# A change to a kernel

A Trainium2 kernel in raw Bass. Each change is traced through the code before it is run; then its result is given, and at the end why.

## The inputs

From the reference program:

~~~python
D_MODEL = 1024
BATCH = 1
SEQ = 256
DEPTH = 2
PLE_DIM = 256
D_FF = 2752
M_HEADS = 4
M_HEAD_DIM = 256
M_WIDTH = M_HEADS * M_HEAD_DIM
M_CHUNK = 64
CONV_K = 4
A_Q_HEADS = 16
A_KV_HEADS = 4
A_HEAD_DIM = 64
A_GROUP = A_Q_HEADS // A_KV_HEADS
A_WIDTH = A_Q_HEADS * A_HEAD_DIM
A_KV_WIDTH = A_KV_HEADS * A_HEAD_DIM
WINDOW = 128
A_BLOCK = 128
EPS = 1e-6
N_IN = 4 * M_WIDTH + 2 * M_HEADS + A_WIDTH + 2 * A_KV_WIDTH + 2 * D_MODEL
D_MIX = D_MODEL
A_DIM = D_MIX // 4
A_GROUPS = 4
A_CHUNK = 128
B_HEAD_DIM = 128
B_DIM = D_MIX // 2
B_HEADS = B_DIM // B_HEAD_DIM
B_CONV = 4
B_CHUNK = 64
C_HEAD_DIM = 64
C_DIM = D_MIX - A_DIM - B_DIM
C_HEADS = C_DIM // C_HEAD_DIM
C_CONFIGS = ((128, 1), (512, 4), (2048, 16))
C_QBLOCK = 128
ROPE_THETA = 10000.0
IN_SIZES = (A_DIM, A_DIM, 3 * B_DIM, B_DIM, B_HEADS, B_HEADS, C_DIM, C_DIM, C_DIM)
D_IN = sum(IN_SIZES)
D_FF_2 = ((8 * D_MODEL // 3 + 127) // 128) * 128
N_EXPERTS = 8
TOP_K = 2
N_DENSE = (DEPTH + 1) // 2
def setup_inputs(seed=0):
    out = dict(first_inputs(seed))
    for name, value in second_inputs(seed + 1).items():
        if name != "x":
            out[name + "_2"] = value
    return out
def setup_inputs(seed=0):
    import zlib
    import numpy as np
    out = dict(_drawn_inputs(seed))
    spreads = {}
    factors = {'ffn1_norm': 2.697,
     'm_conv_b': 8.0,
     'm_igate_b': 46.714,
     'm_out_norm': 3.387,
     'a_q_norm': 8.0,
     'a_k_norm': 6.312,
     'a_sinks': 31.293,
     'ple_norm': 4.234,
     'a_ln_g_2': 26.464,
     'a_ln_b_2': 25.271,
     'a_bs_2': 22.019,
     'b_norm_g_2': 7.558}
    for name, (base, spread) in spreads.items():
        noise = np.random.default_rng([zlib.crc32(name.encode()), seed]).standard_normal(out[name].shape)
        drawn = base * np.exp(spread * noise) if base else spread * noise
        out[name] = __import__('jax').numpy.asarray(drawn.astype(out[name].dtype))
    for name, factor in factors.items():
        out[name] = (out[name] * factor).astype(out[name].dtype)
    return out
~~~

## The kernel

This version passes the check below. Parts that the changes do not touch are left out, as marked.

~~~python
from contextlib import ExitStack, contextmanager
import numpy as np
import concourse.bass as bass
from concourse import mybir
F32 = mybir.dt.float32
F32R = mybir.dt.float32r
U32 = mybir.dt.uint32
ALU = mybir.AluOpType
ACT = mybir.ActivationFunctionType
AX = mybir.AxisListType
P = 128
T = 256
D = 1024
KT = D // P
# ... lines 15 to 19 left out
SLAB = 2048
RAW = 3
SPLIT = 3
WIDE = 256
CHUNKS = 11
# ... lines 25 to 28 left out
B_HEADS = 4
EXPERTS = 8
# ... lines 31 to 43 stand in the diff
    return [(name, at, "rows", 2 * P * j) for j in range(count)]
QK0, V0, O0, I0, AQ0, AK0, AV0, GM0, GA0 = 0, 2048, 3072, 4096, 4104, 5128, 5384, 5640, 6664
# ... lines 46 to 60 left out
    for first in (AV1, AU1, CQ1, CK1, CV1, Z1, Z1 + WIDE):
# ... lines 62 to 64 left out
        s += ffn_stream([("ffn_w_gate_2", "ffn_w_up_2", "ffn_w_down_2", (0,))])
    return s
# ... lines 67 to 72 stand in the diff
        if k < STEPS:
            out += [(k // CHUNKS, 3 * (k % CHUNKS)), (k // CHUNKS, 3 * (k % CHUNKS) + 1)]
# ... lines 75 to 78 left out
    at, n = {}, 0
# ... lines 80 to 88 left out
SMALL_W = KT * GATES
# ... lines 90 to 106 left out
    one = np.zeros((P, N_CONST), np.float32)
# ... lines 108 to 143 left out
class Count:
# ... lines 145 to 147 left out
        self.block = 0
    def get(self, key):
        return self.n.get(key, 0)
    def add(self, key, k=1):
        self.n[key] = self.get(key) + k
        return self.n[key]
    def at(self, name, value):
        assert value > 0, name
        return value
    def next(self, name, k=1):
        return self.at(name, self.add(("seen", name), k))
    def one(self, name):
        self.add(("made", name))
        return 1
    def own(self, name):
        return self.at(name, self.get(("made", name)))
# ... lines 164 to 170 left out
    def align(self):
# ... lines 172 to 178 stand in the diff
gate_abs gate_ln rows_ready conv_done qk_ready sqa_ready an_ready
# ... lines 180 to 186 stand in the diff
    order = expert_slabs() if layers2 == LAYERS else []
    n_slabs = n_dense + len(order)
    PAR, n_par = param_columns()
    ctx = ExitStack()
    with ctx:
        def sb(name, width, dt=F32):
            return ctx.enter_context(nc.sbuf_tensor(name, [P, width], dt))
        def ps(name, banks):
            return ctx.enter_context(nc.psum_tensor(name, [P, banks, 512], F32))
        S = {name: ctx.enter_context(nc.semaphore(name)) for name in SEMS}
        raw = sb("raw", RAW * SLAB)
        wh = sb("wh", SPLIT * SLAB, F32R)
        wl = sb("wl", SPLIT * SLAB, F32R)
        ht = sb("ht", 2 * D)
        U = sb("U", 2 * D)
# ... lines 202 to 205 left out
        swh = sb("swh", SMALL_W, F32R)
        swl = sb("swl", SMALL_W, F32R)
# ... lines 208 to 214 left out
        acc = ps("acc", 4)
        actb = ps("actb", 2)
        dveb = ps("dveb", 2)
# ... lines 218 to 220 left out
        ht3 = ht[:, :].rearrange("p (b d) -> p b d", b=2)
        u3 = U[:, :].rearrange("p (b d) -> p b d", b=2)
        gain3 = gain[:, :].rearrange("p (s d) -> p s d", s=2)
        x2v = x2[:, :].rearrange("p (s k t) -> p s k t", s=2, k=KT)
        x2mv = x2m[:, :].rearrange("p (s k t) -> p s k t", s=2, k=KT)
        h2v = x2m[:, 0:2048].rearrange("p (b s k t) -> p b s k t", b=2, s=2, k=2)
        psv = x2m[:, 2048:3072].rearrange("p (s k t) -> p s k t", s=2, k=2)
        ss, rinv_t, mv_t, st_t, dev = nrm[:, 0:2], nrm[:, 2:4], nrm[:, 4:8], nrm[:, 8:32], nrm[:, 32:34]
        def piece(t3, b, dh):
            return t3[:, b, dh * 512:(dh + 1) * 512]
        def asf(ap):
            return ap.bitcast(F32)
        def c1(name, rows=P, first=0, width=None):
            o, w = CONST[name]
            return con[0:rows, o + first:o + first + (width or w)]
# ... lines 236 to 239 left out
        def cut(width, at=None):
            o = off[0] if at is None else at
            if at is None:
                off[0] += width
            assert o + width <= MIXW, (o, width)
            return mix[:, o:o + width]
# ... lines 246 to 292 left out
        comb = cut(96, at=17840)
# ... lines 294 to 302 left out
        scb2 = BC
# ... lines 304 to 310 stand in the diff
        yb = cut(2 * D, at=12672)
        perm = cut(32, at=11136)
        ids = ctx.enter_context(nc.sbuf_tensor("ids", [P, EXPERTS], U32))
        ixb = ctx.enter_context(nc.sbuf_tensor("ixb", [P, 16], U32))
        SCB, PTB, SMALL, SIL, HF, CACC, QKC = ([a, b] for a, b in (
            (scb, scb2), (ptb, ptb2), (small, small2), (sil, sil2), (hf, hf2), (cacc, cacc2), (qkc, qkvc)))
        def t2(name, first=0, width=None):
# ... lines 318 to 322 left out
        block = ctx.enter_context(nc.Block())
        @block.sync
        def _(sp):
# ... lines 326 to 328 left out
            raw3 = raw[:, :].rearrange("p (r f) -> p r f", r=RAW)
            for r in range(RAW):
                sp.dma_start(raw3[:, r, :], stream[r]).then_inc(S[f"slab_in{r}"], 16)
            def load(n, r):
                sp.wait_ge(S["lo_done"], n - RAW + 1)
                sp.dma_start(raw3[:, r, :], stream[n]).then_inc(S[f"slab_in{r}"], 16)
            turns = n_dense // RAW
            with sp.Fori(1, turns) as i:
                for r in range(RAW):
                    load(i * RAW + r, r)
            for n in range(turns * RAW, n_dense):
# ... lines 340 to 353 stand in the diff
            nc.gpsimd.memset(eps[:, 0:1], EPS)
            nc.gpsimd.memset(eps[:, 1:2], EPS_LN).then_inc(S["setup_done"], 1)
        @block.tensor
        def _(pe):
            c = Count(pe, n_dense)
            owner = {}
            def mm(out, lhs, rhs, start, stop):
                return pe.matmul(out, lhs, rhs, start=start, stop=stop, skip_group_check=True)
            def mm3(out, lh, ll, rh, rl, start, stop):
                mm(out, lh, rh, start, False)
                mm(out, lh, rl, False, False)
                return mm(out, ll, rh, False, stop)
            def unit(who, freed_by):
                k = c.get(who + "_unit")
                c.add(who + "_unit")
                if (who, k % 2) in owner:
                    name, v = owner[who, k % 2]
                    pe.wait_ge(S[name], c.at(name, v))
                owner[who, k % 2] = (freed_by, c.add(("frees", freed_by)))
                return bank_of[who][:, k % 2, :]
# ... lines 374 to 401 left out
            def by_tokens(bank, x, k, b, w, first, width, start, stop):
                h, l = w
                xh, xl = x[:, 0, k, b * P:(b + 1) * P], x[:, 1, k, b * P:(b + 1) * P]
                mm(bank, xh, h[:, first:first + width], start, False)
                mm(bank, xh, l[:, first:first + width], False, False)
                return mm(bank, xl, h[:, first:first + width], False, stop)
# ... lines 408 to 429 left out
            def ffn(chunks):
                c.align()
                def gate_up(k):
                    w = [slab(), None]
                    for b in range(2):
                        bank = unit("act", "h_mul")
                        for i in range(KT):
                            if k == 0 and i % 4 == 0:
                                pe.wait_ge(S["x2_ready"], c.next("x2_ready"))
                            if b == 0 and i == 4:
                                w[1] = slab()
                            m = by_tokens(bank, x2v, i, b, w[i // 4], i % 4 * 512, 512, i == 0, i == KT - 1)
                            if b == 1 and i == 3:
                                m.then_inc(S["slab_used"], 1)
                        m.then_inc(S["slab_used" if b else "g_full"], 1)
                def turn(k):
                    bank = unit("dve", "h_ready")
                    for b in range(2):
                        pe.wait_ge(S["h_mul"], c.next("h_mul"))
                        o = (k % 2) * 512 + b * T
                        for f in range(2):
                            m = pe.transpose(bank[:, f * T + b * P:f * T + (b + 1) * P],
                                             HF[c.block][:, o + f * P:o + (f + 1) * P], c1("ident"))
                    m.then_inc(S["t_full"], 1)
# ... lines 454 to 465 stand in the diff
                def gate_up(k):
# ... lines 467 to 480 left out
                def turn(k):
                    nb = BLOCKS[k // CHUNKS]
                    bank = unit("dve", "h_ready")
                    for b in range(nb):
                        pe.wait_ge(S["h_mul"], c.next("h_mul"))
                        o = (k % 2) * 512 + b * T
                        for f in range(2):
                            m = pe.transpose(bank[:, f * T + b * P:f * T + (b + 1) * P],
                                             HF[c.block][:, o + f * P:o + (f + 1) * P], c1("ident"))
                    m.then_inc(S["t_full"], 1)
                def down(k):
# ... lines 492 to 518 stand in the diff
                    for b in range(BLOCKS[i]):
                        for t in range(2):
# ... lines 521 to 554 stand in the diff
                for k in range(KT):
# ... lines 556 to 558 left out
                m.then_inc(S["dve_full"], 1)
# ... lines 560 to 702 left out
            def layer2(l):
# ... lines 704 to 829 left out
                else:
                    ffn(CHUNKS)
                    turn_tokens(ht3)
# ... lines 833 to 842 stand in the diff
                bank = unit("dve", "dve_free")
                sel = comb[:, 16:32]
# ... lines 845 to 848 left out
                mm(bank[:, 16:24], ones[:, 0:P], sel[:, 8:16], False, True).then_inc(S["dve_full"], 1)
# ... lines 850 to 860 left out
        def _(act):
            c = Count(act, n_dense)
# ... lines 863 to 874 stand in the diff
                return n
# ... lines 876 to 884 left out
            def x_hi(b):
# ... lines 886 to 905 left out
            def bank_in(full=None):
                k = c.get("act_unit")
                c.add("act_unit")
                if full is None:
                    act.wait_ge(S["act_full"], c.next("act_full"))
                else:
                    act.wait_ge(S["slab_used"], c.at("slab_used", full + 1))
                return actb[:, k % 2, :]
# ... lines 914 to 918 left out
            def norm_std(scale=1.0 / D, e=0):
                s = stdbuf()
                go(s[:, 0:T], bank_in()[:, 0:T], ACT.Sqrt, bias=eps[:, e:e + 1], scale=scale).then_inc(S["std_ready"], c.one("std_ready"))
            def ffn(chunks, scaled, beside=None):
                c.align()
# ... lines 924 to 953 stand in the diff
                    k = c.add("dve_unit") - 1
                    act.wait_ge(S["t_full"], c.next("t_full"))
# ... lines 956 to 970 stand in the diff
                        act.wait_ge(S["g_full"], c.next("g_full"))
                    else:
                        act.wait_ge(S["slab_used"], c.at("slab_used", full))
                    if k >= 2:
                        act.wait_ge(S["h_mul"], c.at("h_mul", made[0] + muls(k - 2) + min(b, BLOCKS[(k - 2) // CHUNKS] - 1) + 1))
                    o = (k % 2) * 512 + b * T
                    go(SIL[c.block][:, o:o + T], actb[:, u % 2, 0:T],
                       ACT.Silu).then_inc(S["sil_ready"], c.one("sil_ready"))
                def muls(k):
                    return sum(BLOCKS[j // CHUNKS] for j in range(k))
                c.align()
                made = [c.get(("seen", "h_mul"))]
# ... lines 983 to 989 stand in the diff
                    i = k // CHUNKS
                    if k < STEPS and BLOCKS[i] == 2:
# ... lines 992 to 1001 left out
                    if 1 <= k <= STEPS:
                        u = c.add("dve_unit") - 1
                        w = BLOCKS[(k - 1) // CHUNKS] * P
# ... lines 1005 to 1010 stand in the diff
                    if k >= 2 and (k - 2) % CHUNKS == CHUNKS - 1:
                        j = (k - 2) // CHUNKS
                        if j:
                            act.wait_ge(S["sc_full"], c.at("sc_full", 4 * j))
                        for b in range(BLOCKS[j]):
                            for dh in range(2):
                                if 2 * b + dh < 2 * BLOCKS[j] - 1:
                                    act.wait_ge(S["acc_full"], c.next("acc_full"))
                                else:
# ... lines 1020 to 1030 stand in the diff
            def heads_in(dst, tokens=False):
                n = slab()
# ... lines 1033 to 1271 left out
        def _(dve):
            c = Count(dve, n_dense)
            V = nc.vector
# ... lines 1275 to 1283 stand in the diff
                ahead(n + 2)
                return n
            def bank_in(full=None):
                k = c.get("dve_unit")
                c.add("dve_unit")
                if full is None:
                    dve.wait_ge(S["dve_full"], c.next("dve_full"))
                else:
                    dve.wait_ge(S["slab_used"], c.at("slab_used", full + 1))
                return dveb[:, k % 2, :]
# ... lines 1294 to 1298 left out
                V.tensor_copy(hi, src).then_inc(S["dve_step"], c.one("dve_step"))
# ... lines 1300 to 1356 left out
            def layer_norm(turned=True):
# ... lines 1358 to 1360 left out
                for b in range(2):
# ... lines 1362 to 1380 left out
                    for dh in range(2):
                        STT(piece(ht3, b, dh), piece(u3, b, dh), rinv_t[:, b:b + 1], gb[:, dh * 512:(dh + 1) * 512],
                            ALU.mult, ALU.add).then_inc(S["u_ready"], c.one("u_ready"))
                if turned:
                    x_lo(0)
                    x_lo(1)
# ... lines 1387 to 1409 stand in the diff
                    r = ORDER[i]
                    for t in range(2):
# ... lines 1412 to 1446 stand in the diff
                dve.wait_ge(S["dve_step"], c.own("dve_step"))
                ahead(first + 2)
                n = first
                for k in range(STEPS + 2):
                    i = k // CHUNKS
                    if k < STEPS and BLOCKS[i] == 2:
                        mul(k, 0)
                        ahead(n + 3)
                        mul(k, 1)
# ... lines 1456 to 1463 stand in the diff
                    if 1 <= k <= STEPS:
                        u = c.add("dve_unit") - 1
                        w = BLOCKS[(k - 1) // CHUNKS] * P
# ... lines 1467 to 1483 stand in the diff
                dve.wait_ge(S["sc_done"], c.own("sc_done"))
# ... lines 1485 to 1554 left out
                V.tensor_tensor_scan(F, ones[0:4, :], lf, 0.0, ALU.mult, ALU.add).then_inc(S["dve_step"], c.one("dve_step"))
# ... lines 1556 to 1559 left out
                V.tensor_tensor_scan(M, g, g, 0.0, ALU.max, ALU.max).then_inc(S["dve_step"], c.one("dve_step"))
# ... lines 1561 to 1687 left out
                V.tensor_reduce(st[:, 0:4], sc, AX.X, ALU.max).then_inc(S["dve_step"], c.one("dve_step"))
# ... lines 1689 to 1707 left out
                    V.tensor_reduce(st[:, 12:16], sc, AX.X, ALU.add).then_inc(S["dve_step"], c.one("dve_step"))
# ... lines 1709 to 1829 left out
                V.tensor_copy(g4(QD), BC4[:, :, 1, P:T]).then_inc(S["qd_arg"], c.one("qd_arg"))
# ... lines 1831 to 1838 left out
                    V.tensor_copy(c8(Uc, ch), bank_in()).then_inc(S["u_got"], c.one("u_got"))
# ... lines 1840 to 1875 left out
            def norm_gmlp(l):
# ... lines 1877 to 1900 left out
                    last = TT(gmw[:, g * P:(g + 1) * P], gmw[:, g * P:(g + 1) * P], t2("causal"), ALU.mult)
# ... lines 1902 to 1907 stand in the diff
                for tt in range(2):
                    last = V.max(comb[:, 16 + 8 * tt:24 + 8 * tt], lg[:, 8 * tt:8 * tt + 8])
# ... lines 1910 to 1914 left out
                TT(comb[:, 34:36].unsqueeze(2), m[:, :, 1:2], m[:, :, 0:1], ALU.subtract).then_inc(S["top_arg"], c.one("top_arg"))
# ... lines 1916 to 1921 stand in the diff
                V.reciprocal(comb[:, 38:40], comb[:, 36:38]).then_inc(S["dve_step"], c.one("dve_step"))
                dve.wait_ge(S["dve_step"], c.own("dve_step"))
# ... lines 1924 to 1939 stand in the diff
                key, rank, among, wh_is, idf = rt[:, 0:8], rt[:, 8:16], rt[:, 64:128], rt[:, 128:192], rt[:, 16:24]
# ... lines 1941 to 1943 left out
                STT(key, b[:, 16:24], 8.0, c1("iota"), ALU.mult, ALU.subtract).then_inc(S["dve_step"], c.one("dve_step"))
                TT(sel, b[:, 0:16], sel, ALU.mult).then_inc(S["dve_free"], c.one("dve_free"))
# ... lines 1946 to 1948 left out
                V.tensor_reduce(rank, of8(among), AX.X, ALU.add).then_inc(S["dve_step"], c.one("dve_step"))
# ... lines 1950 to 1954 left out
                V.tensor_reduce(idf, of8(among), AX.X, ALU.add).then_inc(S["dve_step"], c.one("dve_step"))
                dve.wait_ge(S["dve_step"], c.own("dve_step"))
                V.tensor_copy(ids[:, :], idf).then_inc(S["eid_ready"], c.one("eid_ready"))
# ... lines 1958 to 1963 left out
                V.tensor_reduce(perm.rearrange("p (s a) -> p s a", s=4), spread, AX.X, ALU.add).then_inc(S["dve_step"], c.one("dve_step"))
# ... lines 1965 to 1988 left out
def _launch(inputs, layers1, layers2, bacc, run):
# ... lines 1990 to 1992 left out
    for n, (name, at, kind, first) in enumerate(plan):
        w = None if kind == "gu" else inputs[name][at]
        if kind == "cols":
            piece = w[:, first:first + WIDE]
            stream[n].reshape(P, KT, WIDE)[:, :, :piece.shape[1]] = piece.reshape(KT, P, -1).transpose(1, 0, 2)
        elif kind == "gu":
            c, s = first
            for j in range(2):
                piece = inputs[name[j]][at][4 * s * P:4 * (s + 1) * P, WIDE * c:WIDE * (c + 1)]
                stream[n].reshape(P, 4, 2, WIDE)[:, :, j, :piece.shape[1]] = piece.reshape(4, P, -1).transpose(1, 0, 2)
        else:
            piece = w[first:first + 2 * P]
# ... lines 2005 to 2008 left out
    for e in range(EXPERTS):
        gate, up, down = (inputs[name][0, e] for name in ("moe_w_gate_2", "moe_w_up_2", "moe_w_down_2"))
        for c in range(CHUNKS):
            for k in range(2):
                for j, w in ((0, gate), (1, up)):
                    piece = w[4 * k * P:4 * (k + 1) * P, WIDE * c:WIDE * (c + 1)]
# ... lines 2015 to 2062 left out
~~~

## The check

Each version is built for the chip and then run in the instruction-level simulator with its race detector on. The run must end, and the outputs must be finite and agree with the reference within bounds. A version can fail by a data race, a semaphore race, a deadlock, NaN or inf, wrong values, a read of memory that it has not written, or a refusal by the build. The simulator fills memory that was never written with NaN and refuses most reads of bytes that still belong to an earlier tile.

## Change 1, to the kernel above

~~~diff
--- before.py
+++ after.py
@@ -31,13 +31,14 @@
 def ffn_stream(parts):
     chunks = [(g, u, d, at, c) for g, u, d, at in parts for c in range(CHUNKS)]
     out = []
-    for i, (g, u, d, at, c) in enumerate(chunks):
-        out += [((g, u), at, "gu", (c, 0)), ((g, u), at, "gu", (c, 1))]
-        if i:
-            _, _, d0, at0, c0 = chunks[i - 1]
-            out.append((d0, at0, "rows", 2 * P * c0))
-    _, _, d0, at0, c0 = chunks[-1]
-    return out + [(d0, at0, "rows", 2 * P * c0)]
+    for k in range(len(chunks) + 2):
+        if k < len(chunks):
+            g, u, _, at, c = chunks[k]
+            out += [((g, u), at, "gu", (c, 0)), ((g, u), at, "gu", (c, 1))]
+        if k >= 2:
+            _, _, d, at, c = chunks[k - 2]
+            out.append((d, at, "rows", 2 * P * c))
+    return out
 def cols(name, at, first, count):
     return [(name, at, "cols", first + WIDE * j) for j in range(count)]
 def rows(name, at, count):
@@ -67,6 +68,7 @@
 ORDER = (0, 3, 1, 4, 2, 5, 6, 7)
 BLOCKS = tuple(2 if 2 * T // (r + 1) > P else 1 for r in ORDER)
 STEPS = EXPERTS * CHUNKS
+TURN, GATHER, SCATTER = 2, 5, 3
 def expert_slabs():
     out = []
     for k in range(STEPS + 2):
@@ -172,7 +174,8 @@
         for who in ("act_unit", "dve_unit"):
             if self.get(who) % 2:
                 self.add(who)
-SEMS = """slab_in0 slab_in1 slab_in2 hi_done lo_done slab_used setup_in setup_done p_in
+SEMS = """slab_in0 slab_in1 slab_in2 hi_done lo_done slab_used expert_in0 expert_in1 expert_in2 expert_in3
+expert_in4 expert_in5 expert_in6 expert_in7 setup_in setup_done p_in
 row_in0 row_in1 var_ready dev_ready sw_in sw_hi sw_ready acc_full g_full t_full u_ready x_hi h_hi ss_ready rinv_ready pr_ready sp_ready ple_mul
 act_step dve_step act_full dve_full act_free dve_free
 sq_ready std_ready std_taken x2_ready resid sil_ready h_mul h_ready
@@ -180,7 +183,7 @@
 arg_ready w_ready s_ready den_ready hm_ready sqm_ready sigo_ready hm_split sg_ready gated x2m_ready
 sc_masked nmx_ready exp_ready p_ready pt_ready ha_ready psplit_ready out_done
 tab_in gmlp_in gv_arg gv_std top_logits col_ready bc_ready dt_arg dt_ready ec_arg ec_ready g_ready xt_ready x_new ml_ready y_ready
-eid_ready sel_ready oh_ready oht_ready y_out sc_full sc_done gelu_ready gv_ready ya_ready yp_ready cqk_ready rope_ready silz_ready qd_arg qd_exp qd_ready rv_ready u_got wt_ready
+eid_ready logits_out sel_ready oh_ready oht_ready y_out sc_full sc_done gelu_ready gv_ready ya_ready yp_ready cqk_ready rope_ready silz_ready qd_arg qd_exp qd_ready rv_ready u_got wt_ready
 st_ready o_ready vn_ready top_arg top_exp comb_ready""".split()
 def build(nc, stream, experts, x_t, p_t, params, rows_w, small_w, const, const2, gmlp_w, out, layers1=LAYERS, layers2=LAYERS):
     n_dense = stream.shape[0]
@@ -304,7 +307,12 @@
         ptb2 = qkvc[:, 0:2048]
         sil2, hf2 = DT, AT
         mx3 = x2m[:, 2048:4096].rearrange("p (s k t) -> p s k t", s=2, k=KT)
-        slots = cut(T, at=2432)
+        slots = cut(T, at=11168)
+        ring = [raw[:, r * SLAB:(r + 1) * SLAB] for r in range(RAW)]
+        ring += [cut(SLAB, at=r * SLAB) for r in range(4)] + [cut(SLAB, at=15744)]
+        RING = len(ring)
+        def raw_at(m):
+            return raw[:, m % RAW * SLAB:(m % RAW + 1) * SLAB] if m < n_dense else ring[(m - n_dense) % RING]
         rt = cut(1024, at=14720)
         oh = cut(512, at=10624)
         oht = cut(1024, at=11648)
@@ -340,14 +348,17 @@
                 load(n, n % RAW)
             if order:
                 sp.wait_ge(S["eid_ready"], 1)
-                eid = [sp.value_load(ids[0:1, r:r + 1], min_val=0, max_val=EXPERTS - 1) for r in ORDER]
                 for j, (i, w) in enumerate(order):
-                    n = n_dense + j
-                    sp.wait_ge(S["lo_done"], n - RAW + 1)
-                    sp.dma_start(raw3[:, n % RAW, :], experts[eid[i], w]).then_inc(S[f"slab_in{n % RAW}"], 16)
-            sp.wait_ge(S["u_ready"], 4 * (4 * layers1 + 2 * layers2 + (1 if layers1 else 0)))
-            sp.dma_start(out, ht3).then_inc(S["out_done"], 16)
-            sp.wait_ge(S["out_done"], 16)
+                    if w == 0:
+                        eid = sp.value_load(ids[0:1, ORDER[i]:ORDER[i] + 1], min_val=0, max_val=EXPERTS - 1)
+                        number = {i: eid} if i == 0 else {i - 1: number[i - 1], i: eid}
+                    sp.wait_ge(S["lo_done"], n_dense + max(j - RING + 1, 0))
+                    sp.dma_start(ring[j % RING], experts[number[i], w]).then_inc(S[f"expert_in{j % RING}"], 16)
+            normed = 4 * (4 * layers1 + 2 * layers2 + (1 if layers1 else 0))
+            for b in range(2):
+                sp.wait_ge(S["u_ready"], normed - 2 + 2 * b)
+                sp.dma_start(out[:, b, :], ht3[:, b, :]).then_inc(S["out_done"], 16)
+            sp.wait_ge(S["out_done"], 32)
         @block.gpsimd
         def _(pool):
             nc.gpsimd.memset(ones[:, :], 1.0)
@@ -454,12 +465,13 @@
                 def down(k):
                     pe.wait_ge(S["h_ready"], c.next("h_ready"))
                     row_tiles(h2v[:, k % 2], 0, k == 0, k == chunks - 1)
-                for k in range(chunks):
-                    gate_up(k)
-                    if k:
-                        down(k - 1)
-                    turn(k)
-                down(chunks - 1)
+                for k in range(chunks + 2):
+                    if k < chunks:
+                        gate_up(k)
+                    if 1 <= k <= chunks:
+                        turn(k - 1)
+                    if k >= 2:
+                        down(k - 2)
             def moe():
                 def source(i):
                     return x2v if i % 2 == 0 else mx3
@@ -492,27 +504,22 @@
                     i = k // CHUNKS
                     pe.wait_ge(S["h_ready"], c.next("h_ready"))
                     w = slab()
+                    if k % CHUNKS == 0 and i:
+                        pe.wait_ge(S["y_out"], c.next("y_out", 2 * BLOCKS[i - 1]))
                     for b in range(BLOCKS[i]):
                         for dh in range(2):
-                            if k % CHUNKS == 0 and i:
-                                pe.wait_ge(S["sc_done"], c.at("sc_done", 4 * (i - 1) + 2 * b + dh + 1))
                             for f in range(2):
                                 m = by_tokens(acc[:, 2 * b + dh, :], h2v[:, k % 2], f, b, w, f * D + dh * 512, 512,
                                               k % CHUNKS == 0 and f == 0, k % CHUNKS == CHUNKS - 1 and f == 1)
                             if k % CHUNKS == CHUNKS - 1 and b * 2 + dh < 2 * BLOCKS[i] - 1:
                                 m.then_inc(S["acc_full"], 1)
                     m.then_inc(S["slab_used"], 1)
-                def scatter(i):
-                    pe.wait_ge(S["y_out"], c.next("y_out", 2 * BLOCKS[i]))
-                    if i:
-                        pe.wait_ge(S["sc_done"], c.at("sc_done", 4 * i))
-                    for t in range(2):
-                        for dh in range(2):
-                            for b in range(BLOCKS[i]):
-                                o = (i % 2) * 512 + b * T + t * P
-                                m = mm(acc[:, 2 * t + dh, :], oht[:, o:o + P], yb[:, b * D + dh * 512:b * D + (dh + 1) * 512],
-                                       b == 0, b == BLOCKS[i] - 1)
-                            m.then_inc(S["sc_full"], 1)
+                def scatter(i, t, dh, bank):
+                    for b in range(BLOCKS[i]):
+                        o = (i % 2) * 512 + b * T + t * P
+                        m = mm(bank, oht[:, o:o + P], yb[:, b * D + dh * 512:b * D + (dh + 1) * 512],
+                               b == 0, b == BLOCKS[i] - 1)
+                    m.then_inc(S["sc_full"], 1)
                 def turn_onehot(i):
                     pe.wait_ge(S["oh_ready"], c.next("oh_ready"))
                     bank = unit("dve", "oht_ready")
@@ -521,34 +528,36 @@
                             m = pe.transpose(bank[:, b * T + t * P:b * T + (t + 1) * P],
                                              oh[:, t * T + b * P:t * T + (b + 1) * P], c1("ident"))
                     m.then_inc(S["t_full"], 1)
-                def gather(i, first, count):
+                def gather(i, g):
                     n = BLOCKS[i] * P
                     per = 512 // n
-                    for g in range(first, first + count):
-                        bank = unit("dve", "x2_ready")
-                        for j in range(per):
-                            for t in range(2):
-                                m = mm(bank[:, j * n:(j + 1) * n], ht3[:, t, (g * per + j) * P:(g * per + j + 1) * P],
-                                       oh[:, t * T:t * T + n], t == 0, t == 1)
-                        m.then_inc(S["t_full"], 1)
+                    bank = unit("dve", "x2_ready")
+                    for j in range(per):
+                        for t in range(2):
+                            m = mm(bank[:, j * n:(j + 1) * n], ht3[:, t, (g * per + j) * P:(g * per + j + 1) * P],
+                                   oh[:, t * T:t * T + n], t == 0, t == 1)
+                    m.then_inc(S["t_full"], 1)
                 turn_onehot(0)
-                gather(0, 0, 2 * BLOCKS[0])
+                for g in range(2 * BLOCKS[0]):
+                    gather(0, g)
                 for k in range(STEPS + 2):
+                    i, at = k // CHUNKS, k % CHUNKS
                     if k < STEPS:
                         gate_up(k)
-                    if k > 2 and (k - 2) % CHUNKS == 0:
-                        scatter((k - 2) // CHUNKS - 1)
                     if 1 <= k <= STEPS:
                         turn(k - 1)
+                    if i + 1 < EXPERTS and GATHER <= at < GATHER + 2 * BLOCKS[i + 1]:
+                        gather(i + 1, at - GATHER)
                     if k >= 2:
                         down(k - 2)
-                    i = k // CHUNKS + 1
-                    if i < EXPERTS and k % CHUNKS == 5:
-                        turn_onehot(i)
-                        gather(i, 0, BLOCKS[i])
-                    if i < EXPERTS and k % CHUNKS == 6:
-                        gather(i, BLOCKS[i], BLOCKS[i])
-                scatter(EXPERTS - 1)
+                    if i + 1 < EXPERTS and at == TURN:
+                        turn_onehot(i + 1)
+                    if 1 <= i < EXPERTS and SCATTER <= at < SCATTER + 4:
+                        scatter(i - 1, (at - SCATTER) // 2, (at - SCATTER) % 2, unit("dve", "sc_done"))
+                pe.wait_ge(S["y_out"], c.next("y_out", 2 * BLOCKS[-1]))
+                for t in range(2):
+                    for dh in range(2):
+                        scatter(EXPERTS - 1, t, dh, unit("dve", "sc_done") if t else acc[:, 2 + dh, :])
             def small_weights(bank):
                 pe.wait_ge(S["sw_ready"], c.next("sw_ready"))
                 pe.wait_ge(S["x2_ready"], c.next("x2_ready", 4))
@@ -833,10 +842,17 @@
             def route():
                 pe.wait_ge(S["sw_ready"], c.next("sw_ready"))
                 pe.wait_ge(S["x2_ready"], c.at("x2_ready", c.get(("seen", "x2_ready")) + 4))
+                bank = unit("dve", "logits_out")
+                for k in range(KT):
+                    o = k * EXPERTS
+                    m = mm3(bank[0:EXPERTS, 0:T], swh[:, o:o + EXPERTS], swl[:, o:o + EXPERTS],
+                            x2v[:, 0, k, :], x2v[:, 1, k, :], k == 0, k == KT - 1)
+                m.then_inc(S["dve_full"], 1)
+                pe.wait_ge(S["logits_out"], c.next("logits_out"))
                 bank = unit("dve", "top_logits")
-                for b in range(2):
-                    for k in range(KT):
-                        m = by_tokens(bank[:, b * 8:b * 8 + 8], x2v, k, b, (swh, swl), 8 * k, 8, k == 0, k == KT - 1)
+                for t in range(2):
+                    m = pe.transpose(bank[:, 8 * t:8 * t + 8], rt[0:EXPERTS, 512 + t * P:512 + (t + 1) * P],
+                                     c1("ident", EXPERTS, 0, EXPERTS))
                 m.then_inc(S["dve_full"], 1)
                 c.add(("seen", "x2_ready"), 4)
                 pe.wait_ge(S["sel_ready"], c.next("sel_ready"))
@@ -863,12 +879,14 @@
             go = nc.scalar.activation
             def ahead(to):
                 for m in c.due(to):
-                    r, d = m % RAW, m % SPLIT
-                    act.wait_ge(S[f"slab_in{r}"], c.at(f"slab_in{r}", 16 * (m // RAW + 1)))
+                    d = m % SPLIT
+                    if m < n_dense:
+                        act.wait_ge(S[f"slab_in{m % RAW}"], 16 * (m // RAW + 1))
+                    else:
+                        act.wait_ge(S[f"expert_in{(m - n_dense) % RING}"], 16 * ((m - n_dense) // RING + 1))
                     if m >= SPLIT:
                         act.wait_ge(S["slab_used"], c.at("slab_used", m - SPLIT + 1))
-                    go(wh[:, d * SLAB:(d + 1) * SLAB], raw[:, r * SLAB:(r + 1) * SLAB],
-                       ACT.Copy).then_inc(S["hi_done"], c.one("hi_done"))
+                    go(wh[:, d * SLAB:(d + 1) * SLAB], raw_at(m), ACT.Copy).then_inc(S["hi_done"], c.one("hi_done"))
             def slab():
                 n = c.slab()
                 ahead(n + 2)
@@ -924,30 +942,34 @@
                 c.add("act_unit", 2 * chunks)
                 ahead(c.get("slab") + 2)
                 made = c.get(("seen", "h_mul"))
-                for k in range(chunks):
-                    n = c.get("slab")
-                    for b in range(2):
-                        if b == 0:
-                            act.wait_ge(S["g_full"], c.next("g_full"))
-                            if scaled and k == 0:
-                                act.wait_ge(S["rinv_ready"], c.next("rinv_ready"))
-                        else:
-                            act.wait_ge(S["slab_used"], c.at("slab_used", n + 2))
-                        if k >= 2:
-                            act.wait_ge(S["h_mul"], c.at("h_mul", made + 2 * (k - 2) + b + 1))
-                        o = (k % 2) * 512 + b * T
-                        go(SIL[c.block][:, o:o + T], actb[:, b, 0:T], ACT.Silu,
-                           scale=rinv_t[:, b:b + 1] if scaled else 1.0).then_inc(S["sil_ready"], c.one("sil_ready"))
-                        ahead(n + 3 + b)
-                    c.add("slab", 3 if k else 2)
-                    act.wait_ge(S["t_full"], c.next("t_full"))
-                    go(h2v[:, k % 2, 0], dveb[:, k % 2, :].rearrange("p (f t) -> p f t", f=2),
-                       ACT.Copy).then_inc(S["h_hi"], c.one("h_hi"))
-                    if k:
-                        ahead(n + 5)
+                n = c.get("slab")
+                c.add("slab", 3 * chunks)
+                for k in range(chunks + 2):
+                    if k < chunks:
+                        for b in range(2):
+                            if b == 0:
+                                act.wait_ge(S["g_full"], c.next("g_full"))
+                                if scaled and k == 0:
+                                    act.wait_ge(S["rinv_ready"], c.next("rinv_ready"))
+                            else:
+                                act.wait_ge(S["slab_used"], c.at("slab_used", n + 2))
+                            if k >= 2:
+                                act.wait_ge(S["h_mul"], c.at("h_mul", made + 2 * (k - 2) + b + 1))
+                            o = (k % 2) * 512 + b * T
+                            go(SIL[c.block][:, o:o + T], actb[:, b, 0:T], ACT.Silu,
+                               scale=rinv_t[:, b:b + 1] if scaled else 1.0).then_inc(S["sil_ready"], c.one("sil_ready"))
+                            ahead(n + 3 + b)
+                        n += 2
+                    if 1 <= k <= chunks:
+                        act.wait_ge(S["t_full"], c.next("t_full"))
+                        go(h2v[:, (k - 1) % 2, 0], dveb[:, (k - 1) % 2, :].rearrange("p (f t) -> p f t", f=2),
+                           ACT.Copy).then_inc(S["h_hi"], c.one("h_hi"))
+                    if k >= 2:
+                        n += 1
+                        if k < chunks:
+                            ahead(n + 2)
                     if beside is not None:
                         beside(k)
-                c.add("slab")
                 c.add(("seen", "h_mul"), 2 * chunks)
             def moe():
                 def oht_copy(i):
@@ -956,15 +978,14 @@
                     n = BLOCKS[i] * T
                     go(oht[:, (i % 2) * 512:(i % 2) * 512 + n], dveb[:, k % 2, 0:n],
                        ACT.Copy).then_inc(S["oht_ready"], c.one("oht_ready"))
-                def slots_hi(i, first, count):
+                def slots_hi(i, g):
                     n = BLOCKS[i] * P
                     per = 512 // n
                     x = x2v if i % 2 == 0 else mx3
-                    for g in range(first, first + count):
-                        k = c.add("dve_unit") - 1
-                        act.wait_ge(S["t_full"], c.next("t_full"))
-                        go(x[:, 0, g * per:(g + 1) * per, 0:n], dveb[:, k % 2, :].rearrange("p (k t) -> p k t", k=per),
-                           ACT.Copy).then_inc(S["x_hi"], c.one("x_hi"))
+                    k = c.add("dve_unit") - 1
+                    act.wait_ge(S["t_full"], c.next("t_full"))
+                    go(x[:, 0, g * per:(g + 1) * per, 0:n], dveb[:, k % 2, :].rearrange("p (k t) -> p k t", k=per),
+                       ACT.Copy).then_inc(S["x_hi"], c.one("x_hi"))
                 def silu(k, b, full):
                     u = c.add("act_unit") - 1
                     if full is None:
@@ -983,7 +1004,8 @@
                 first = c.get("slab")
                 c.slabs = n_slabs
                 oht_copy(0)
-                slots_hi(0, 0, 2 * BLOCKS[0])
+                for g in range(2 * BLOCKS[0]):
+                    slots_hi(0, g)
                 ahead(first + 2)
                 n = first
                 for k in range(STEPS + 2):
@@ -1005,6 +1027,9 @@
                         act.wait_ge(S["t_full"], c.next("t_full"))
                         go(h2v[:, (k - 1) % 2, 0, :, 0:w], dveb[:, u % 2, :].rearrange("p (f t) -> p f t", f=2)[:, :, 0:w],
                            ACT.Copy).then_inc(S["h_hi"], c.one("h_hi"))
+                    at = k % CHUNKS
+                    if i + 1 < EXPERTS and GATHER <= at < GATHER + 2 * BLOCKS[i + 1]:
+                        slots_hi(i + 1, at - GATHER)
                     if k >= 2:
                         n += 1
                         ahead(n + 2)
@@ -1020,11 +1045,10 @@
                                     act.wait_ge(S["slab_used"], c.at("slab_used", n))
                                 go(yb[:, b * D + dh * 512:b * D + (dh + 1) * 512], acc[:, 2 * b + dh, :],
                                    ACT.Copy).then_inc(S["y_out"], c.one("y_out"))
-                    if i + 1 < EXPERTS and k % CHUNKS == 5:
+                    if i + 1 < EXPERTS and at == TURN:
                         oht_copy(i + 1)
-                        slots_hi(i + 1, 0, BLOCKS[i + 1])
-                    if i + 1 < EXPERTS and k % CHUNKS == 6:
-                        slots_hi(i + 1, BLOCKS[i + 1], BLOCKS[i + 1])
+                    if 1 <= i < EXPERTS and SCATTER <= at < SCATTER + 4:
+                        c.add("dve_unit")
             def std512(scale):
                 s = stdbuf()
                 go(s, bank_in(), ACT.Sqrt, bias=eps[:, 0:1], scale=scale).then_inc(S["std_ready"], c.one("std_ready"))
@@ -1275,9 +1299,9 @@
             TT, STT, TS = V.tensor_tensor, V.scalar_tensor_tensor, V.tensor_scalar
             def ahead(to):
                 for m in c.due(to):
-                    r, d = m % RAW * SLAB, m % SPLIT * SLAB
+                    d = m % SPLIT * SLAB
                     dve.wait_ge(S["hi_done"], c.at("hi_done", m + 1))
-                    TT(wl[:, d:d + SLAB], raw[:, r:r + SLAB], asf(wh[:, d:d + SLAB]),
+                    TT(wl[:, d:d + SLAB], raw_at(m), asf(wh[:, d:d + SLAB]),
                        ALU.subtract).then_inc(S["lo_done"], c.one("lo_done"))
             def slab():
                 n = c.slab()
@@ -1387,23 +1411,27 @@
             def ffn(chunks, up_scale, beside=None):
                 c.align()
                 ahead(c.get("slab") + 2)
-                for k in range(chunks):
-                    n = c.get("slab")
-                    for b in range(2):
-                        dve.wait_ge(S["sil_ready"], c.next("sil_ready"))
-                        o = (k % 2) * 512 + b * T
-                        STT(HF[c.block][:, o:o + T], actb[:, b, T:2 * T], up_scale(k, b), SIL[c.block][:, o:o + T],
-                            ALU.mult, ALU.mult).then_inc(S["h_mul"], c.one("h_mul"))
-                        ahead(n + 3 + b)
-                    c.add("slab", 3 if k else 2)
-                    dve.wait_ge(S["h_hi"], c.next("h_hi"))
-                    TT(h2v[:, k % 2, 1], dveb[:, k % 2, :].rearrange("p (f t) -> p f t", f=2),
-                       asf(h2v[:, k % 2, 0]), ALU.subtract).then_inc(S["h_ready"], c.one("h_ready"))
-                    if k:
-                        ahead(n + 5)
+                n = c.get("slab")
+                c.add("slab", 3 * chunks)
+                for k in range(chunks + 2):
+                    if k < chunks:
+                        for b in range(2):
+                            dve.wait_ge(S["sil_ready"], c.next("sil_ready"))
+                            o = (k % 2) * 512 + b * T
+                            STT(HF[c.block][:, o:o + T], actb[:, b, T:2 * T], up_scale(k, b), SIL[c.block][:, o:o + T],
+                                ALU.mult, ALU.mult).then_inc(S["h_mul"], c.one("h_mul"))
+                            ahead(n + 3 + b)
+                        n += 2
+                    if 1 <= k <= chunks:
+                        dve.wait_ge(S["h_hi"], c.next("h_hi"))
+                        TT(h2v[:, (k - 1) % 2, 1], dveb[:, (k - 1) % 2, :].rearrange("p (f t) -> p f t", f=2),
+                           asf(h2v[:, (k - 1) % 2, 0]), ALU.subtract).then_inc(S["h_ready"], c.one("h_ready"))
+                    if k >= 2:
+                        n += 1
+                        if k < chunks:
+                            ahead(n + 2)
                     if beside is not None:
                         beside(k)
-                c.add("slab")
             def moe():
                 def onehot(i):
                     n = BLOCKS[i] * P
@@ -1412,35 +1440,33 @@
                         last = TS(oh[:, t * T:t * T + n], slots[:, 0:n], perm[:, 16 + 8 * t + r:17 + 8 * t + r], None,
                                   ALU.is_equal)
                     last.then_inc(S["oh_ready"], c.one("oh_ready"))
-                def slots_lo(i, first, count):
+                def slots_lo(i, g):
                     n = BLOCKS[i] * P
                     per = 512 // n
                     x = x2v if i % 2 == 0 else mx3
-                    for g in range(first, first + count):
-                        k = c.add("dve_unit") - 1
-                        dve.wait_ge(S["x_hi"], c.next("x_hi"))
-                        TT(x[:, 1, g * per:(g + 1) * per, 0:n], dveb[:, k % 2, :].rearrange("p (k t) -> p k t", k=per),
-                           asf(x[:, 0, g * per:(g + 1) * per, 0:n]), ALU.subtract).then_inc(S["x2_ready"], c.one("x2_ready"))
+                    k = c.add("dve_unit") - 1
+                    dve.wait_ge(S["x_hi"], c.next("x_hi"))
+                    TT(x[:, 1, g * per:(g + 1) * per, 0:n], dveb[:, k % 2, :].rearrange("p (k t) -> p k t", k=per),
+                       asf(x[:, 0, g * per:(g + 1) * per, 0:n]), ALU.subtract).then_inc(S["x2_ready"], c.one("x2_ready"))
                 def mul(k, b):
                     u = c.add("act_unit") - 1
                     dve.wait_ge(S["sil_ready"], c.next("sil_ready"))
                     o = (k % 2) * 512 + b * T
                     TT(HF[c.block][:, o:o + T], actb[:, u % 2, T:2 * T], SIL[c.block][:, o:o + T],
                        ALU.mult).then_inc(S["h_mul"], c.one("h_mul"))
-                def add_up(i):
+                def add_up(i, t, dh, bank):
                     r = ORDER[i]
-                    for t in range(2):
-                        if i:
-                            dve.wait_ge(S["sc_done"], c.own("sc_done"))
-                        for dh in range(2):
-                            dve.wait_ge(S["sc_full"], c.next("sc_full"))
-                            STT(piece(u3, t, dh), acc[:, 2 * t + dh, :], perm[:, 8 * t + r:8 * t + r + 1], piece(u3, t, dh),
-                                ALU.mult, ALU.add).then_inc(S["sc_done"], c.one("sc_done"))
+                    if i:
+                        dve.wait_ge(S["sc_done"], c.at("sc_done", 4 * (i - 1) + 2 * t + dh + 1))
+                    dve.wait_ge(S["sc_full"], c.next("sc_full"))
+                    STT(piece(u3, t, dh), bank, perm[:, 8 * t + r:8 * t + r + 1], piece(u3, t, dh),
+                        ALU.mult, ALU.add).then_inc(S["sc_done"], c.one("sc_done"))
                 first = c.get("slab")
                 c.slabs = n_slabs
                 onehot(0)
                 c.add("dve_unit")
-                slots_lo(0, 0, 2 * BLOCKS[0])
+                for g in range(2 * BLOCKS[0]):
+                    slots_lo(0, g)
                 for t in range(2):
                     last = TS(u3[:, t, :], ht3[:, t, :], ALPHA, None, ALU.mult)
                 last.then_inc(S["dve_step"], c.one("dve_step"))
@@ -1456,8 +1482,6 @@
                     elif k < STEPS:
                         ahead(n + 3)
                         mul(k, 0)
-                    if k > 2 and (k - 2) % CHUNKS == 0:
-                        add_up((k - 2) // CHUNKS - 1)
                     if k < STEPS:
                         ahead(n + 4)
                         n += 2
@@ -1467,17 +1491,24 @@
                         dve.wait_ge(S["h_hi"], c.next("h_hi"))
                         TT(h2v[:, (k - 1) % 2, 1, :, 0:w], dveb[:, u % 2, :].rearrange("p (f t) -> p f t", f=2)[:, :, 0:w],
                            asf(h2v[:, (k - 1) % 2, 0, :, 0:w]), ALU.subtract).then_inc(S["h_ready"], c.one("h_ready"))
+                    at = k % CHUNKS
+                    if i + 1 < EXPERTS and GATHER <= at < GATHER + 2 * BLOCKS[i + 1]:
+                        slots_lo(i + 1, at - GATHER)
                     if k >= 2:
                         n += 1
                         ahead(n + 2)
-                    if i + 1 < EXPERTS and k % CHUNKS == 3:
+                    if i + 1 < EXPERTS and at == TURN - 1:
                         onehot(i + 1)
-                    if i + 1 < EXPERTS and k % CHUNKS == 5:
+                    if i + 1 < EXPERTS and at == TURN:
                         c.add("dve_unit")
-                        slots_lo(i + 1, 0, BLOCKS[i + 1])
-                    if i + 1 < EXPERTS and k % CHUNKS == 6:
-                        slots_lo(i + 1, BLOCKS[i + 1], BLOCKS[i + 1])
-                add_up(EXPERTS - 1)
+                    if 1 <= i < EXPERTS and SCATTER <= at < SCATTER + 4:
+                        u = c.add("dve_unit") - 1
+                        add_up(i - 1, (at - SCATTER) // 2, (at - SCATTER) % 2, dveb[:, u % 2, :])
+                for t in range(2):
+                    for dh in range(2):
+                        if t:
+                            u = c.add("dve_unit") - 1
+                        add_up(EXPERTS - 1, t, dh, dveb[:, u % 2, :] if t else acc[:, 2 + dh, :])
             def last_norm():
                 g = gain_row()
                 gb = gain_row()
@@ -1902,6 +1933,8 @@
                 TT(g2, g2, two(gmw[:, 768:1024]), ALU.add).then_inc(S["gv_ready"], c.one("gv_ready"))
             def route():
                 b = bank_in()
+                V.tensor_copy(rt[0:EXPERTS, 512:512 + T], b[0:EXPERTS, 0:T]).then_inc(S["logits_out"], c.one("logits_out"))
+                b = bank_in()
                 lg = comb[:, 0:16]
                 V.tensor_copy(lg, b[:, 0:16]).then_inc(S["top_logits"], c.one("top_logits"))
                 dve.wait_ge(S["top_logits"], c.own("top_logits"))
@@ -1916,6 +1949,13 @@
                 dve.wait_ge(S["top_arg"], c.own("top_arg"))
                 V.tensor_copy(comb[:, 48:64], ixb[:, :]).then_inc(S["dve_step"], c.one("dve_step"))
                 dve.wait_ge(S["dve_step"], c.own("dve_step"))
+                first, second, sel = comb[:, 64:80], comb[:, 80:96], comb[:, 16:32]
+                for tt in range(2):
+                    TS(first[:, 8 * tt:8 * tt + 8], c1("iota"), comb[:, 48 + 8 * tt:49 + 8 * tt], None, ALU.is_equal)
+                    last = TS(second[:, 8 * tt:8 * tt + 8], c1("iota"), comb[:, 49 + 8 * tt:50 + 8 * tt], None, ALU.is_equal)
+                last.then_inc(S["dve_step"], c.one("dve_step"))
+                dve.wait_ge(S["dve_step"], c.own("dve_step"))
+                TT(sel, first, second, ALU.add).then_inc(S["sel_ready"], c.one("sel_ready"))
                 dve.wait_ge(S["top_exp"], c.next("top_exp"))
                 TS(comb[:, 36:38], comb[:, 32:34], 1.0, None, ALU.add).then_inc(S["dve_step"], c.one("dve_step"))
                 dve.wait_ge(S["dve_step"], c.own("dve_step"))
@@ -1924,16 +1964,14 @@
                 TT(comb[:, 40:42], comb[:, 32:34], comb[:, 38:40], ALU.mult).then_inc(S["dve_step"], c.one("dve_step"))
                 dve.wait_ge(S["dve_step"], c.own("dve_step"))
                 for tt in range(2):
-                    TS(comb[:, 64 + 8 * tt:72 + 8 * tt], c1("iota"), comb[:, 48 + 8 * tt:49 + 8 * tt],
-                       comb[:, 38 + tt:39 + tt], ALU.is_equal, ALU.mult)
-                    last = TS(comb[:, 80 + 8 * tt:88 + 8 * tt], c1("iota"), comb[:, 49 + 8 * tt:50 + 8 * tt],
-                              comb[:, 40 + tt:41 + tt], ALU.is_equal, ALU.mult)
+                    last = TS(first[:, 8 * tt:8 * tt + 8], first[:, 8 * tt:8 * tt + 8], comb[:, 38 + tt:39 + tt], None, ALU.mult)
                 last.then_inc(S["dve_step"], c.one("dve_step"))
                 dve.wait_ge(S["dve_step"], c.own("dve_step"))
-                TT(lg, comb[:, 64:80], comb[:, 80:96], ALU.add).then_inc(S["comb_ready"], c.one("comb_ready"))
+                for tt in range(2):
+                    o = slice(8 * tt, 8 * tt + 8)
+                    last = STT(lg[:, o], second[:, o], comb[:, 40 + tt:41 + tt], first[:, o], ALU.mult, ALU.add)
+                last.then_inc(S["comb_ready"], c.one("comb_ready"))
                 dve.wait_ge(S["comb_ready"], c.own("comb_ready"))
-                sel = comb[:, 16:32]
-                TS(sel, lg, 0.0, None, ALU.is_gt).then_inc(S["sel_ready"], c.one("sel_ready"))
                 V.tensor_tensor_scan(slots, ones[:, :], ones[:, :], 0.0, ALU.mult, ALU.add)
                 dve.wait_ge(S["sel_ready"], c.own("sel_ready"))
                 b = bank_in()
~~~

### Trace

1. Hunks, in order.
- `ffn_stream`: a chunk's down slab now comes two chunks after its gate/up slabs.
- `TURN, GATHER, SCATTER = 2, 5, 3`.
- `SEMS`: adds `expert_in0..7` and `logits_out`.
- Buffers: `slots` moves to 11168. `ring` has 3 raw slots plus mix 0..8192 and 15744..17792, so RING = 8; `raw_at` picks the slot.
- SP: expert loads go through `ring`, ids are loaded at `w == 0`, and `out` is stored in two halves.
- Dense `ffn` on PE, ACT and DVE: lag-two pipeline over `h2v`, `HF`, `SIL`, `dveb`.
- MoE on PE: the `y_out` wait moves into `down`; `scatter` writes dve banks one quarter at a time; `gather` is one group per step; the schedule moves.
- ACT and DVE MoE: matching `slots_hi`/`slots_lo`, `oht_copy`, `add_up` steps.
- Route: logits are computed expert-major, copied to `rt[0:8, 512:768]` and transposed; `sel` is built from two equality masks.

2. Dense stream order. PE takes slabs s, s+1 (k=0), s+2, s+3 (k=1), s+4, s+5 and then s+6 = down(0) (k=2). The new `ffn_stream` emits that same order. ACT at k=2 has n = s+4 and waits `slab_used` for n+2 = s+6, which counts slabs s to s+5, the end of gate_up(2). At the last gate chunk, n ends at s+3·chunks−2 and `ahead(n + 2)` covers both remaining downs. The counts agree.

3. Are the dense buffers reused too early? ACT in trip k writes `h2v[:, (k-1)%2]`, last read by down(k-3). It first waits `t_full` for turn(k-1), which PE issues after down(k-3). The Trainium skill's TensorE page says matmuls complete in program order, so that read is over. `HF` half k%2 was read by turn(k-2), and gate_up(k), which signals `g_full`, follows it on PE. `dveb` reuse goes through `unit("dve", "h_ready")`. These three close. `beside(k)` now also runs for k = chunks and chunks+1; the callbacks are left out and cannot be judged.

4. Expert ring. Slab j goes to `ring[j % 8]` after `lo_done >= n_dense + j - 7`, which means slab j−8 has been subtracted, and that subtraction followed its `hi_done`. ACT waits `16 * (j // 8 + 1)` on that slot's own semaphore, so increments of two loads do not mix. For ids, at k = 11 the entry (1, 0) gives `number = {0, 1}`; the downs (0, 29) and (0, 32) still find key 0. In the printed mix map, perm is 11136..11168, slots 11168..11424, oht from 11648, rt 14720..15744, the ring slot 15744..17792, and comb starts at 17840. No overlap is visible. What else lives in mix 0..8192 is left out.

5. Output halves. `last_norm`, like `layer_norm`, increments `u_ready` with dh innermost, so `normed - 2` follows both pieces of b=0 and `normed` follows b=1. Each store raises `out_done` by 16, and 32 is awaited.

6. Route. DVE copies bank rows 0..8 to `rt[0:8, 512:768]` and increments `logits_out`. PE waits for it before the two transposes, whose operands are [8,128] and an 8×8 identity. `sel` reuses comb 16:32, whose earlier reader increments `top_arg`, awaited by `dve.wait_ge(S["top_arg"], c.own("top_arg"))`. `first` and `second` are awaited through `dve_step` before each use. The closing order is sound in the printed lines.

7. MoE bank order. Per trip PE takes dve units as turn, gather, turn_onehot, scatter. ACT and DVE advance `dve_unit` in that same order, skipping with `c.add` where the other engine consumes. BLOCKS is (2,1,2,1,2,1,1,1). `down(11i)` waits y_out of expert i−1, raised by ACT in trip 11i+1, and PE reaches that wait in trip 11i+2. No cycle appears. `yb` is overwritten for expert j only after `sc_full >= 4 * j`, and the scatters of experts 0..j−1 give exactly 4j.

8. Does `oht` still hold expert i−1 when `scatter(i - 1, ...)` reads it? `oht` has two halves of 512. `oht_copy(i)` writes `oht[:, (i % 2) * 512:...]`, and `scatter` reads `o = (i % 2) * 512 + b * T + t * P`. In block i, `at == TURN` (2) runs `turn_onehot(i + 1)` and `oht_copy(i + 1)`. Only at = 3..6 does `scatter(i - 1, ...)` run. Since i+1 and i−1 have the same parity, they name the same half.

9. By hand with i = 1. At k = 13 PE transposes the one-hot of expert 2 and ACT copies 512 columns to `oht[:, 0:512]`. At k = 14..17 PE runs scatter(0) from `oht[:, 0:512]`, meant to be expert 0's one-hot, which by then is expert 2's. The removed code had scatter(0) at k = 13 (`(k - 2) % CHUNKS == 0`) and the turn for expert 2 at k = 16 (`k % CHUNKS == 5`), so the change reverses the order.

10. Is it a race or an ordered overwrite? The dve units around there are turn_onehot(2) = m (k=13), turn(13) = m+1 and scatter(0,0,0) = m+2 (k=14). Unit m+2 is the same bank as m, whose owner is `oht_ready`, so PE waits for `oht_copy(2)` before the first scatter matmul. The read is therefore ordered after the overwrite on every schedule. `oht_copy(2)` itself overwrites data that no scatter had yet read, so no unordered pair arises; the next write of half 0, `oht_copy(4)` at k = 35, follows a `t_full` that PE raises after scatter(0). The bytes are finite 0/1 data of the wrong expert.

11. Extent. It recurs for i = 1..6: scatter(1) with expert 3, scatter(2) with 4, scatter(3) with 5, scatter(4) with 6 (first 256 columns), scatter(5) with 7. Only experts 6 and 7 in this order scatter correctly. `add_up` multiplies by the true expert's token weights, so tokens routed to expert 0 receive zero or another slot's row.

12. Tail. The last expert uses one block, so acc banks 2 and 3 are free for t = 0, having last served i = 4 whose y_out was awaited. The t = 1 banks record frees 29 and 30 while the real `sc_done` values are 31 and 32. This matters only if a later PE dve unit exists, and `last_norm`'s body is left out.

13. Weighing. The overwrite of `oht` is certain on every schedule and ordered by `oht_ready`, so it should surface as finite wrong outputs. The unseen ring neighbours in mix, the `beside` callbacks and the tail free count are only possible races. The forecast is wrong values.

Verdict before the run: it gives wrong values (chance of passing: 4 in 100).

### Result

The version failed with a data race.

~~~text
PsumBankConflict: PSUM bank conflict (core 0): Activation READ(dveb) and the earlier PE WRITE(dveb) both use PSUM bank 6, partitions 0-31, and nothing orders them: the earlier instruction is PE instruction #10939 and engine Activation is only synchronized with PE instructions through #10935.
Prior Instruction I-14042 :  PE Matmult out=[dt.float32@dveb_set+256:[[1024, 128], [1, 256]]] in=[dt.float32@mix_set+10880:[[17936, 128], [1, 256]], dt.float32@ht_set+1152:[[2048, 128], [1, 128]]] start_tensor_calc=False stop_tensor_calc=True tile_size=(128, 128) tile_position=(0, 0)  update:S[t_full]++1
Current Instruction I-21777 : ACT Activation wait:S[t_full]>=104 out=[dt.float32@mix_set+11648:[[17936, 128], [1, 512]]] in=[dt.float32@dveb_set:[[1024, 128], [1, 512]], 0, 1, 0] func=ActivationFunctionType.Copy  update:S[oht_ready]++1
~~~

## Trying a fix

ACT's 512-column copy to `mix_set+11648` awaits `t_full` 104 and reads bank 6, `dveb` bank 0. It is `oht_copy(0)`: PE #10939, with inputs `mix_set+10880` and `ht_set+1152`, is the last matmul of `gather(0, 0)`, and ACT is synchronized only through #10935, likely the end of `turn_onehot(0)`. So PE put the one-hot in bank 1 and the gather in bank 0. The added `unit("dve", "logits_out")` and its `bank_in()` flip the parity on PE and DVE; ACT's `moe` calls `c.align()`, theirs do not. All three must align there, which needs no hidden ACT count. Two more slips: steps 8 to 10's `oht` overwrite needs every scatter before the next same-half turn, and step 12's frees need 31 and 32.

~~~diff
--- before.py
+++ after.py
@@ -69,5 +69,5 @@
 BLOCKS = tuple(2 if 2 * T // (r + 1) > P else 1 for r in ORDER)
 STEPS = EXPERTS * CHUNKS
-TURN, GATHER, SCATTER = 2, 5, 3
+TURN, GATHER, SCATTER = 6, 7, 2
 def expert_slabs():
     out = []
@@ -538,4 +538,5 @@
                                    oh[:, t * T:t * T + n], t == 0, t == 1)
                     m.then_inc(S["t_full"], 1)
+                c.align()
                 turn_onehot(0)
                 for g in range(2 * BLOCKS[0]):
@@ -556,4 +557,5 @@
                         scatter(i - 1, (at - SCATTER) // 2, (at - SCATTER) % 2, unit("dve", "sc_done"))
                 pe.wait_ge(S["y_out"], c.next("y_out", 2 * BLOCKS[-1]))
+                c.add(("frees", "sc_done"), 2)
                 for t in range(2):
                     for dh in range(2):
@@ -1464,4 +1466,5 @@
                 first = c.get("slab")
                 c.slabs = n_slabs
+                c.align()
                 onehot(0)
                 c.add("dve_unit")
~~~

With PE and DVE aligned, `turn_onehot(0)` and `oht_copy(0)` share bank 0. Scatters run at steps 2 to 5, after `down` awaited `y_out`; the one-hot turns at 6, and gathers take 7 to 10, inside the 11 chunks. The overwrite of `oht` then follows its last reader through `t_full`. Remaining risks are the left-out tenants of mix 0 to 8192, the `beside` callbacks and the left-out `x2_ready` waits in `gate_up`, now closer to the last gather. Passing is more likely than not. Chance of passing: 72 in 100.

The patched version passed the check.

The run confirms that the patched version passes; it was not run on a chip. The two `c.align()` calls cure the bank fault. The new constants give up the change's steps for turn, gather and scatter: the last gather of a two-block expert now sits one step before that expert's `gate_up`. No run tested the constants or the `sc_done` line alone.

## Why change 1 failed

The rule that decides the case comes from the code: each engine counts `dve_unit` for itself, and `k % 2` names a bank, so PE, ACT and DVE must enter `moe` with the same parity. A `t_full` count orders ACT after the right transpose but does not choose the bank. ACT's `c.align()` makes ACT's count even. Before the change PE and DVE entered `moe` with an even count too, since banks would otherwise have differed; the added unit made their counts odd, and ACT's stayed even.

A second rule holds for `oht`: its half may be refilled only after its last scatter, because `oht_ready` orders the bank and not the lifetime of the data.

A chip would be harmed: ACT would copy the wrong bank into `oht`, and the Trainium skill's PSUM page makes a PE write and a ScalarE read of one bank and quadrant, if they fall at the same time, a `PSUM_COLLISION`.

The trace in hindsight. Step 7 stopped short at "ACT and DVE advance `dve_unit` in that same order". That order within a trip holds; equal parity at the start was assumed, and that was false. Step 6 passed `route` without counting its units, though the diff adds one `unit("dve", "logits_out")` and one `bank_in()`. ACT's printed `c.align()` before `made`, against none before PE's `turn_onehot(0)` or DVE's `first = c.get("slab")`, showed the rest.

Step 10's "no unordered pair arises" assumed that ACT reads the bank that PE filled, which already failed at the first MoE unit. The `oht` overwrite of steps 8 to 11 is real in the printed arithmetic, but its effect alone was not run; the patched version no longer has it. The patched version also corrects the free count of step 12. Step 13 ranked a later fault first.

To carry over. When a change adds a unit to a two-bank rotation that each engine counts for itself, recount the parity on every engine at the next shared phase, noting which of them call `align`.
